# A change to a kernel

A Trainium2 kernel in Tile. Each change is traced through the code before it is run; then its result is given, and at the end why.

## The inputs

From the reference program:

~~~python
D_MODEL = 1024
BATCH = 1
SEQ = 256
DEPTH = 2
HEAD_DIM = 64
ROPE_DIM = HEAD_DIM // 4
ROPE_THETA = 500000.0
NORM_EPS = 1e-6
ATTN_SCALE = HEAD_DIM ** -0.5
NEG_INF = -1e30
FORCE_SCORE = 1e4
Q_CHUNK = 128
A_HEADS = 6
A_WIDTH = A_HEADS * HEAD_DIM
A_PATTERNS = ((128, 1), (512, 4), (2048, 16))
A_BLOCK = 128
B_HEADS = 4
B_WIDTH = B_HEADS * HEAD_DIM
CMP_BLOCK = 32
CMP_STRIDE = 16
CMP_HIDDEN = 128
SEL_BLOCK = 64
SEL_TOP = 16
WIN_SIZE = 512
WIN_BLOCK = 128
C_HEADS = 4
C_WIDTH = C_HEADS * HEAD_DIM
MOBA_BLOCK = 256
MOBA_TOP = 3
MOBA_Q_CHUNK = 64
IN_SIZES = (A_WIDTH, A_WIDTH, A_WIDTH, A_WIDTH,
            B_WIDTH, HEAD_DIM, HEAD_DIM, HEAD_DIM, HEAD_DIM, HEAD_DIM, HEAD_DIM, 3 * B_HEADS, B_WIDTH,
            C_WIDTH, C_WIDTH, C_WIDTH, C_WIDTH,
            D_MODEL, D_MODEL, D_MODEL)
IN_WIDTH = sum(IN_SIZES)
kernel_name = 'hybrid_dilated_nsa_moba_block'
_drawn_inputs = setup_inputs
def setup_inputs(seed: int = 0) -> dict:
    key = jax.random.key(seed)
    ks = jax.random.split(key, 20)
    def nrm(k, shape, fan_in):
        return jax.random.normal(k, shape, jnp.float32) * fan_in ** -0.5
    def gain(k, shape):
        return 1.0 + 0.05 * jax.random.normal(k, shape, jnp.float32)
    return {
        'x': jax.random.normal(ks[0], (BATCH, SEQ, D_MODEL), jnp.float32),
        'positions': jnp.broadcast_to(jnp.arange(SEQ, dtype=jnp.int32)[None, :], (BATCH, SEQ)),
        'norm_g': gain(ks[1], (DEPTH, D_MODEL)),
        'w_in': nrm(ks[2], (DEPTH, D_MODEL, IN_WIDTH), D_MODEL),
        'q_norm_a': gain(ks[3], (DEPTH, HEAD_DIM)),
        'k_norm_a': gain(ks[4], (DEPTH, HEAD_DIM)),
        'q_norm_b': gain(ks[5], (DEPTH, HEAD_DIM)),
        'k_norm_b': gain(ks[6], (DEPTH, HEAD_DIM)),
        'q_norm_c': gain(ks[7], (DEPTH, HEAD_DIM)),
        'k_norm_c': gain(ks[8], (DEPTH, HEAD_DIM)),
        'cmp_pos': 0.1 * jax.random.normal(ks[9], (DEPTH, CMP_BLOCK, HEAD_DIM), jnp.float32),
        'cmp_k_w1': nrm(ks[10], (DEPTH, CMP_BLOCK * HEAD_DIM, CMP_HIDDEN), CMP_BLOCK * HEAD_DIM),
        'cmp_k_w2': nrm(ks[11], (DEPTH, CMP_HIDDEN, HEAD_DIM), CMP_HIDDEN),
        'cmp_v_w1': nrm(ks[12], (DEPTH, CMP_BLOCK * HEAD_DIM, CMP_HIDDEN), CMP_BLOCK * HEAD_DIM),
        'cmp_v_w2': nrm(ks[13], (DEPTH, CMP_HIDDEN, HEAD_DIM), CMP_HIDDEN),
        'w_br_a': nrm(ks[14], (DEPTH, A_WIDTH, D_MODEL), A_WIDTH),
        'w_br_b': nrm(ks[15], (DEPTH, B_WIDTH, D_MODEL), B_WIDTH),
        'w_br_c': nrm(ks[16], (DEPTH, C_WIDTH, D_MODEL), C_WIDTH),
        'w_out': nrm(ks[17], (DEPTH, D_MODEL, D_MODEL), D_MODEL),
    }
def setup_inputs(seed=0):
    import zlib
    import numpy as np
    out = dict(_drawn_inputs(seed))
    spreads = {}
    factors = {'norm_g': 3.184,
     'q_norm_a': 8.0,
     'k_norm_a': 8.0,
     'q_norm_b': 8.0,
     'k_norm_b': 8.0,
     'q_norm_c': 8.0,
     'k_norm_c': 8.0,
     'cmp_pos': 4.378}
    for name, (base, spread) in spreads.items():
        noise = np.random.default_rng([zlib.crc32(name.encode()), seed]).standard_normal(out[name].shape)
        drawn = base * np.exp(spread * noise) if base else spread * noise
        out[name] = jnp.asarray(drawn.astype(out[name].dtype))
    for name, factor in factors.items():
        out[name] = (out[name] * factor).astype(out[name].dtype)
    return out
~~~

## The kernel

This version passes the check below. Parts that the changes do not touch are left out, as marked.

~~~python
import math
from contextlib import ExitStack
import numpy as np
import concourse.bass as bass
import concourse.tile as tile
from concourse import mybir
from concourse._compat import with_exitstack
F32 = mybir.dt.float32
F32R = mybir.dt.float32r
I32 = mybir.dt.int32
BF16 = mybir.dt.bfloat16
AF = mybir.ActivationFunctionType
ALU = mybir.AluOpType
AX = mybir.AxisListType
PSUM = bass.MemoryType.PSUM
P = 128
S = 256
D = 1024
L = 2
KT = D // P
HD = 64
EPS = 1e-6
BIG = 1e30
NCMP = 15
QA, KA, VA, ZA = 0, 384, 768, 1152
QB, KCB, VCB, GB, ZB = 1536, 1792, 1856, 2176, 2188
QC, KC, VC, ZC = 2444, 2700, 2956, 3212
GATE = 3468
C_ID, C_MC, C_MA, C_MX, C_RV, C_END = 0, 128, 512, 896, 928, 930
F_FR, F_PI, F_GN, F_PO, F_END = 0, 16, 96, 104, 106
# ... lines 31 to 45 left out
def freq_array():
    f = np.float32(500000.0) ** (-np.arange(8, dtype=np.float32) / np.float32(8))
    c = np.zeros((P, F_GN), np.float32)
    c[:, :F_PI] = np.tile(f, 2)[None]
    c[:, F_PI:] = np.repeat(np.array(inv_two_pi_parts(), np.float32), 16)[None]
    return c
WO = ((0, 3), (3, 6), (6, 8))
FIRST = [("b0", 0, 0), ("b0", 0, 1)]
def weight_blocks():
    out = []
    for l in range(L):
        def cols(key, *rs):
            for h in range(2):
                out.append(((key, l, h), [('w_in', l, 4 * h, 4 * h + 4, rs)]))
        cols("b0", (QB, QB + 320))
        cols("b1", (VCB + 64, VCB + 128), (VCB + 192, VCB + 256), (VCB + 128, VCB + 192),
             (VCB + 256, VCB + 320), (VCB, VCB + 64), (GB, GB + 12))
        cols("zb", (ZB, ZB + 256))
        for i in range(3):
            cols(f"a{i}", (QA + 384 * i, QA + 384 * i + 384))
        for i in range(2):
            cols(f"c{i}", (QC + 384 * i, QC + 384 * i + 384))
        cols("za", (ZA, ZA + 384))
        cols("zc", (ZC, ZC + 256))
        def gate(key, c0):
            for i, (k0, k1) in enumerate(WO):
                out.append(((key, l, i), [('w_in', l, k0, k1, ((c0, c0 + 512),))]))
        def branch(b, i):
            out.append((("br" + b, l, i), [('w_br_' + b, l, 0, 3 if b == "a" else 2, ((512 * i, 512 * i + 512),))]))
        for z, b in ((1, "b"), (0, "a")):
            for i in range(2):
# ... lines 77 to 82 left out
        for h in range(2):
            for i, (k0, k1) in enumerate(WO):
                out.append((("wo", l, h, i), [('w_out', l, k0, k1, ((512 * h, 512 * h + 512),))]))
    return out
def block_shape(b):
    return sum(p[3] - p[2] for p in b[1]), sum(r[1] - r[0] for r in b[1][0][4])
NPART = 5
def inv_two_pi_parts():
    from fractions import Fraction
    x = Fraction(10 ** 69, 6283185307179586476925286766559005768394338798750211641949889184615632)
    out = []
    for _ in range(NPART):
        q = Fraction(2) ** (math.floor(math.log2(float(x))) - 11)
        v = (x // q) * q
        out.append(float(v))
        x -= v
    return out
@with_exitstack
def hybrid_kernel(ctx, tc, x, fst, norm_g, rowsin, gbin, cw1, cw2, wst, cst, frq, out):
    nc = tc.nc
    V, A, G, T = nc.vector, nc.scalar, nc.gpsimd, nc.tensor
    cp = ctx.enter_context(tc.tile_pool(name="cp", bufs=1))
    wp = ctx.enter_context(tc.tile_pool(name="wp", bufs=1))
    sp = ctx.enter_context(tc.tile_pool(name="sp", bufs=2))
    ps_mm = ctx.enter_context(tc.tile_pool(name="ps_mm", bufs=3, space=PSUM))
    ps_s = ctx.enter_context(tc.tile_pool(name="ps_s", bufs=2, space=PSUM))
    ps_t = ctx.enter_context(tc.tile_pool(name="ps_t", bufs=2, space=PSUM))
    ps_o = ctx.enter_context(tc.tile_pool(name="ps_o", bufs=1, space=PSUM))
    def mmps(name):
        return ps_mm.tile([P, 512], F32, tag="mm", name=name)
    def sps(name):
        return ps_s.tile([P, 512], F32, tag="s", name=name)
    def ops(name):
        return ps_o.tile([P, 512], F32, tag="o", name=name)
    def tps(name):
        return ps_t.tile([P, 512], F32, tag="t", name=name)
    ctx.enter_context(tc.manual_schedule(engines={mybir.EngineType.PE}))
    junk_w = sp.tile([P, 512], F32, tag="f2", bufs=3, name="junk_w")
    V.memset(junk_w[:, 0:P], 1.0)
    halfneg = cp.tile([P, 16], F32, name="halfneg")
    V.memset(halfneg, -0.5)
    warm = cp.tile([P, 1], F32, name="warm")
    A.activation(warm, halfneg[:, 0:1], AF.Sin)
    xr = cp.tile([P, 2, D], F32, name="xr")
    cs = cp.tile([P, C_END], F32, name="cs")
    rows = sp.tile([44, P], F32, tag="pe", bufs=6, name="rows")
    gbc = cp.tile([P, 6, L, 16], F32, name="gbc")
    xv = x.rearrange("b (t p) d -> p (b t) d", p=P)
    fq = cp.tile([P, F_END], F32, name="fq")
    nc.scalar.dma_start(out=fq, in_=frq)
    gn, posi = fq[:, F_GN:F_GN + KT], fq[:, F_PO:F_PO + 2].bitcast(I32)
    first = [sp.tile([P, 4, S + 320], F32, tag=tg, bufs=1, name=f"first{h}") for h, tg in enumerate(("yh", "gt"))]
    GQ = {"a": 0, "b": 1, "c": 2}
    GK = {"a": 3, "b": 4, "c": 5}
    ngb = {}
    def load_ngb(l):
        ngb[l] = sp.tile([P, D], F32, tag="big4", bufs=1, name=f"ngb{l}")
        nc.sync.dma_start(out=ngb[l], in_=norm_g[l].partition_broadcast(P))
    ident = cs[:, C_ID:C_ID + P]
    def behind(d, other):
        tc.add_manual_dep(d.ins, other.ins.name, mybir.DependencyInfo(
            mybir.DependencyClass.NoSync, mybir.DependencyReason.DATA), reason="order of issue")
    AFTER = {"b1": 0, "zb": 1}
    CHUNKS = {FIRST[0]: (1, 1, 2), FIRST[1]: (2, 2)}
    HALVES = ("b0", "b1", "zb", "a0", "a1", "a2", "c0", "c1")
    xdone, xturn, xmid, xadd = {}, {}, {}, {}
    class Stream:
        def __init__(self, ahead):
            self.items, self.done, self.out, self.ahead = weight_blocks(), 0, {}, ahead
            self.dma = self.follow = None
            self.pre = []
            self.pos = {b[0]: i for i, b in enumerate(self.items)}
            self.off, o = [], 0
            for b in self.items:
                kt, n = block_shape(b)
                self.off.append(o)
                o += 0 if b[0] in FIRST else P * kt * n
        def emit(self, i):
            key = self.items[i][0]
# ... lines 162 to 164 left out
            hi = wp.tile([P, 1536], F32R, tag="hi", bufs=5, name="hi_" + nm)
            lo = wp.tile([P, 1536], F32R, tag="lo", bufs=5, name="lo_" + nm)
            hv, lv = [z[:, :m].rearrange("p (k n) -> p k n", k=kt) for z in (hi, lo)]
            self.out[key] = hv, lv
            if key in FIRST:
                st, at = first[key[2]], 0
                for c in CHUNKS[key]:
                    sl, k0 = slice(at, at + c), 4 * key[2] + at
                    self.dma = nc.sync.dma_start(out=st[:, sl], in_=fst[:, k0:k0 + c])
                    for k in range(k0, k0 + c):
                        take_xt(k)
                    self.split(key, hv[:, sl], lv[:, sl], st[:, sl, S:])
                    at += c
                return
            raw = wp.tile([P, 1536], F32, tag="raw", bufs=3, name="raw_" + nm)
            src = wst[o:o + P * m].rearrange("(p m) -> p m", p=P)
            self.dma = nc.sync.dma_start(out=raw[:, :m], in_=src)
            if self.follow is not None:
                behind(self.dma, self.follow)
                self.follow = None
            cuts = (0, kt // 2, kt) if key[0] in HALVES else (0, kt)
            for c0, c1 in zip(cuts, cuts[1:]):
                sl = slice(c0 * n, c1 * n)
                self.split(key, hi[:, sl], lo[:, sl], raw[:, sl])
        def split(self, key, hi, lo, raw):
            a = A.activation(hi, raw, AF.Copy)
            v = V.tensor_tensor(lo, raw, hi.bitcast(F32), ALU.subtract)
            if self.pre:
                behind(v, self.pre.pop(0))
            if key[0] in AFTER and key[1]:
                ready = xdone[key[1], AFTER[key[0]]]
                if key[0] == "b1":
                    ready = xmid[key[1]] if key[2] else (ready[0], xadd[key[1]])
                for d, other in zip((a, v), ready):
                    behind(d, other)
        def get(self, key):
            self.upto(self.pos[key] + 1 + self.ahead)
            return self.out[key]
        def upto(self, want):
            while self.done < min(want, len(self.items)):
                self.emit(self.done)
                self.done += 1
    ws = Stream(2)
    tb = cp.tile([P, 2, 16], F32, name="tb")
    ts = cp.tile([P, 2, 16], F32, name="ts")
    ctab = cp.tile([P, 6, L, 2, 16], F32, name="ctab")
    stab = cp.tile([P, 6, L, 2, 16], F32, name="stab")
    def rope_head():
        n = NPART * 16
        pr, rd = [sp.tile([P, 512], F32, tag="xn", bufs=3, name="rp_" + z) for z in ("pr", "rd")]
        ang, al, tu, r2, posf = [rd[:, o:o + w] for o, w in ((160, 16), (176, 16), (192, 32), (224, 32), (256, 2))]
# ... lines 216 to 230 left out
        def minus_fraction(x, y):
            V.tensor_scalar(y, x, magic, None, ALU.add)
            V.tensor_scalar(y, y, magic, None, ALU.subtract)
            return V.tensor_tensor(x, y, x, ALU.subtract)
# ... lines 235 to 247 left out
    def rope_products():
        gl = gbc.rearrange("p i l d -> p (i l) d")
        cv = ctab.rearrange("p i l t d -> p (i l) t d")
        sv = stab.rearrange("p i l t d -> p (i l) t d")
        n = 6 * L
        def mul(dst, tab, g, w):
            last = V.tensor_tensor(dst, tab.unsqueeze(1).broadcast_to([P, n, 2, w]),
                                     g.unsqueeze(2).broadcast_to([P, n, 2, w]), ALU.mult)
            return last
        mul(cv, tb, gl, 16)
        mul(sv[:, :, :, 0:8], ts[:, :, 0:8], gl[:, :, 8:16], 8)
        ws.pre.append(mul(sv[:, :, :, 8:16], ts[:, :, 8:16], gl[:, :, 0:8], 8))
    gcol = cp.tile([P, 44], F32, name="gcol")
    def gain_columns():
        for r in range(2):
            G.memset(rows[0:12, r * HD:r * HD + 16], 1.0)
        pt = tps("pt_rows")
        T.transpose(pt[:, :44], rows, ident[:44, :44])
        V.tensor_scalar(gcol[:, 0:6], pt[:, 0:6], -0.125, None, ALU.mult)
        V.tensor_copy(gcol[:, 6:44], pt[:, 6:44])
    def gvec(i, l):
        return gcol[:, 2 * i + l:2 * i + l + 1]
    def rstd(ms, n):
        G.tensor_tensor(ms, ms, halfneg[:, :n], ALU.pow)
    xhl = cp.tile([P, KT, 2, S], F32R, name="xhl")
    xh, xl = xhl[:, :, 0], xhl[:, :, 1]
    xstat = {}
    ones = cp.tile([P, P], F32, name="ones")
    V.memset(ones, 1.0)
    r0 = cp.tile([P, 3, 2], F32, name="r0")
    rB = cp.tile([P, S], F32, name="rB")
    pads = [cp.tile([P, 56], F32, name="pad0")]
    dg = sp.tile([P, D], F32, tag="big4", bufs=1, name="dg")
    def take_xt(k):
        xT = first[k // 4][:, k % 4, 0:S]
        A.activation(xh[:, k], xT, AF.Copy, scale=gn[:, k:k + 1])
        v = V.scalar_tensor_tensor(xl[:, k], xT, gn[:, k:k + 1], xh[:, k].bitcast(F32), ALU.mult, ALU.subtract)
        if k == 0:
            behind(v, rope[-1])
    def token_scales():
        ms = sp.tile([P, 2], F32, tag="nx_ss", name="ms0")
        for t in range(2):
            A.activation(dg, xr[:, t], AF.Square, scale=1.0 / 32, accum_out=ms[:, t:t + 1])
        V.tensor_scalar(r0[:, 0], ms, EPS, None, ALU.add)
        G.tensor_tensor(r0[:, 0], r0[:, 0], halfneg[:, :2], ALU.pow)
        V.tensor_scalar(r0[:, 1], r0[:, 0], 0.125, None, ALU.mult)
        V.tensor_scalar(r0[:, 2], r0[:, 0], 0.5, None, ALU.mult)
    def token_row():
        for t in range(2):
            A.activation(dg[:, t * P:(t + 1) * P], ident, AF.Copy, scale=r0[:, 0, t:t + 1])
        pt = tps("pt_rB")
        T.matmul(pt[:, :S], ones, dg[:, :S], start=True, stop=True)
        A.activation(rB, pt[:, :S], AF.Copy)
    def square_x(l, t, h):
        if (l, t) not in xstat:
            xstat[l, t] = sp.tile([P, 2], F32, tag="nx_ss", name=f"nss{l}_{t}")
        junk = sp.tile([P, 512], F32, tag="xn", bufs=3, name=f"junk{l}_{t}_{h}")
        xmid[l] = A.activation(junk, xr[:, t, h * 512:(h + 1) * 512], AF.Square, scale=1.0 / 32, accum_out=xstat[l, t][:, h:h + 1]), None
    xns = {}
    def norm_x(l, t):
        nm = f"{l}_{t}"
        ss = xstat[l, t]
        r = sp.tile([P, 1], F32, tag="nx_r", name="nr" + nm)
        V.scalar_tensor_tensor(r, ss[:, 0:1], EPS, ss[:, 1:2], ALU.add, ALU.add)
        rstd(r, 1)
        for h in range(2):
            xns[t, h] = xn = sp.tile([P, 512], F32, tag="xn", bufs=3, name=f"xn{nm}_{h}")
            sl = slice(h * 512, (h + 1) * 512)
            xmid[l] = xmid[l][0], V.scalar_tensor_tensor(xn, xr[:, t, sl], r, ngb[l][:, sl], ALU.mult, ALU.mult)
    def turn_x(l, t):
        for h in range(2):
            pt = tps(f"ptx{l}_{t}_{h}")
            for j in range(4):
                T.transpose(pt[:, j * P:(j + 1) * P], xns[t, h][:, j * P:(j + 1) * P], ident)
            pv = pt.rearrange("p (k n) -> p k n", k=4)
            dh = xh[:, 4 * h:4 * h + 4, t * P:(t + 1) * P]
            xdone[l, t] = (
                A.activation(dh, pv, AF.Copy),
                V.tensor_tensor(xl[:, 4 * h:4 * h + 4, t * P:(t + 1) * P], pv, dh.bitcast(F32), ALU.subtract))
    def proj_tok(l, key, n, t):
        pt = mmps(f"pj_{key}_{l}_{t}")
        for h in range(2):
            wh, wl = ws.get((key, l, h))
            for j in range(4):
                k = 4 * h + j
                a, b = xh[:, k, t * P:(t + 1) * P], xl[:, k, t * P:(t + 1) * P]
                T.matmul(pt[:, :n], a, wh[:, j], start=(k == 0), stop=False)
                T.matmul(pt[:, :n], a, wl[:, j], start=False, stop=False)
                T.matmul(pt[:, :n], b, wh[:, j], start=False, stop=(k == KT - 1))
            if h == 0:
                ag.step()
        return pt
    def proj_both(l, key, n):
        pts = [sps(f"pj_{key}_{l}_{t}") if (key, t) == ("b1", 1) else mmps(f"pj_{key}_{l}_{t}") for t in range(2)]
        def part(k, z, stop=False):
            w = ws.get((key, l, k // 4))[z]
            for t, pt in enumerate(pts):
                for y in (xh,) if z else (xh, xl):
                    T.matmul(pt[:, :n], y[:, k, t * P:(t + 1) * P], w[:, k % 4], start=(k == 0 and y is xh and not z),
                             stop=stop)
        for k in range(KT):
            part(k, 0)
            if k:
                part(k - 1, 1)
        part(KT - 1, 1, True)
        return pts
    def proj_feat(l, key, f0, nf, nm):
        w = [ws.get((key, l, h)) for h in range(2)]
        pts = []
        for f in range(nf):
            fs = slice((f0 + f) * P, (f0 + f + 1) * P)
            pt = ((sps, tps)[f] if (l, key) == (0, "zb") else mmps)(nm + f"_{f}")
            for k in range(KT):
                wh, wl = w[k // 4]
                T.matmul(pt, wh[:, k % 4, fs], xhl[:, k].rearrange("p i s -> p (i s)"), start=(k == 0), stop=False)
                T.matmul(pt[:, 0:S], wl[:, k % 4, fs], xh[:, k], start=False, stop=(k == KT - 1))
            if f == 0:
                ag.step()
            pts.append(pt)
        return pts
    def norm_rope(l, t, ps, segs, nm):
        n = sum(s[1] for s in segs)
        sq = sp.tile([P, 6, HD + 1], F32, tag="xn", bufs=3, name="sq" + nm)[:, :n]
        V.memset(sq[:, :, HD:], EPS)
        A.activation(sq[:, :, 0:HD], ps.rearrange("p (h d) -> p h d", d=HD), AF.Square,
                     scale=0.125 if l else r0[:, 1, t:t + 1])
        r = sp.tile([P, 6], F32, tag="qr", name="qr" + nm)
        V.tensor_reduce(r[:, :n], sq, AX.X, ALU.add)
        rstd(r[:, :n], n)
        qn = sp.tile([P, 6, HD], F32, tag="qn", bufs=4, name="qn" + nm)
        pv, rv = ps.rearrange("p (h d) -> p h d", d=HD), r[:, :n].unsqueeze(2).broadcast_to([P, n, HD])
        if l:
            V.tensor_tensor(qn[:, :n], pv, rv, ALU.mult)
        else:
            V.scalar_tensor_tensor(qn[:, :n], pv, r0[:, 0, t:t + 1], rv, ALU.mult, ALU.mult)
        E = G
        ra = sp.tile([P, 6, 16], F32, tag="ra", bufs=1, name="ra" + nm)
        rb = sp.tile([P, 6, 16], F32, tag="rb", name="rb" + nm)
        for h0, hn, gi in segs:
            hs = slice(h0, h0 + hn)
            E.tensor_tensor(ra[:, hs], qn[:, hs, 0:16],
                            ctab[:, gi, l, t].unsqueeze(1).broadcast_to([P, hn, 16]), ALU.mult)
            for o in (0, 8):
                E.tensor_tensor(rb[:, hs, o:o + 8], qn[:, hs, 8 - o:16 - o],
                                stab[:, gi, l, t, o:o + 8].unsqueeze(1).broadcast_to([P, hn, 8]), ALU.mult)
        E.tensor_tensor(qn[:, :n, 0:16], ra[:, :n], rb[:, :n], ALU.add)
        return qn
    def plain(l, t):
        return 1.0 if l else r0[:, 0, t:t + 1]
    def half(l, t):
        return 0.5 if l else r0[:, 2, t:t + 1]
    SLS = (slice(0, 128), slice(128, 384))
    class Unit:
        def __init__(self, nm, qT, kT, vv, mask, po, prow, gate=None, first=True, last=True, pre=0, extra=None):
            self.__dict__.update(locals())
        def score(self, t):
            if t == 0:
                self.st = sps("s_" + self.nm)
            c1 = self.pre + 128
            o, n = (0, c1) if t == 0 else (c1, self.pre + 256)
            T.matmul(self.st[:, o:o + n], self.qT[:, t * P:(t + 1) * P], self.kT[:, 0:n], start=True, stop=True)
        def soft(self):
            st, nm, c1 = self.st, self.nm, self.pre + 128
            m = sp.tile([P, 2], F32, tag="m", bufs=6, name="m_" + nm)
            den = sp.tile([P, 2], F32, tag="den", bufs=6, name="den_" + nm)
            pe = sp.tile([P, 384], F32, tag="pe", bufs=6, name="pe_" + nm)
# ... lines 414 to 421 left out
            r = sp.tile([P, 2], F32, tag="r", bufs=6, name="r_" + nm)
# ... lines 423 to 428 left out
        def turn(self):
            pt = tps("pt_" + self.nm)
            for i in range(3):
                T.transpose(pt[:, i * P:(i + 1) * P], self.pe[:, i * P:(i + 1) * P], ident)
            self.pT = self.pe
            A.activation(self.pT, pt[:, :384], AF.Copy)
        def value(self, kt):
            o = self.po()[self.prow:self.prow + 64]
            if kt == 0:
                T.matmul(o[:, 0:256], self.vv(0), self.pT[:, 0:256], start=self.first, stop=False)
            else:
                T.matmul(o[:, 128:256], self.vv(1), self.pT[:, 256:384], start=False, stop=self.last)
    def pair(units):
        def scores():
            for t in range(2):
                for u in units:
                    u.score(t)
            for u in units:
                u.soft()
        def values():
            for kt in range(2):
                for u in units:
                    u.value(kt)
        return [scores] + [u.turn for u in units] + [values]
    class Agenda:
        def __init__(self):
            self.at, self.half, self.due = 0, 0, {}
        def add(self, later, f, rank=0):
            self.due.setdefault(self.at + later, []).append((rank, f))
        def step(self):
            at = self.at if self.half else self.at - 0.5
            for _, f in sorted(self.due.pop(at, []), key=lambda z: z[0]):
                f()
            self.at += self.half
            self.half = 1 - self.half
        def end(self):
            if not self.half:
                self.step()
            self.step()
    ag = Agenda()
    mC, mA = cs[:, C_MC:C_MC + 384], cs[:, C_MA:C_MA + 384]
    cw = {}
    def load_compress(l):
        w1t = sp.tile([P, 2, 16, P], F32, tag="gt", bufs=1, name=f"w1l{l}")
        w2t = sp.tile([HD, 2, 3, HD], F32, tag="w2", bufs=1, name=f"w2l{l}")
        for i in range(2):
            behind(nc.sync.dma_start(out=w1t[:, i], in_=cw1[l, :, i]), ws.dma)
        behind(nc.sync.dma_start(out=w2t, in_=cw2[l]), ws.dma)
        cw[l] = w1t, w2t
    for l in range(L):
        LN = f"l{l}"
        qTb = sp.tile([P, 2, S], F32, tag="qTb", bufs=1, name="qTb" + LN)
        kTb = sp.tile([P, 2, 16 + S], F32, tag="kTb", bufs=1, name="kTb" + LN)
        G.memset(kTb[:, 0, NCMP:16], 0.0)
        kc2 = sp.tile([P, 2, P], F32, tag="kc2", bufs=1, name="kc2" + LN)
        vb = sp.tile([P, 2, 2, HD], F32, tag="vb", bufs=1, name="vb" + LN)
        gs = sp.tile([P, 2, 3, 4], F32, tag="gs", bufs=1, name="gs" + LN)
        vct = sp.tile([NCMP, HD], F32, tag="vct", bufs=1, name="vct" + LN)
        silz = sp.tile([P, 7, S], F32, tag="silz", bufs=1, name="silz" + LN)
        if l == 0:
            pads.append(sp.tile([P, 8], F32, tag="pad1", bufs=1, name="pad1"))
        ogt = [sp.tile([P, 2, n, S], F32R, tag=tg, bufs=1, name=f"og{n}{tg}{LN}")
               for n, tg in ((3, "oga"), (2, "ogb"))]
        where = [(0, 0), (0, 1), (0, 2), (1, 0), (1, 1), (2, 0), (2, 1)]
        def b0(t, pj=None):
            pj = proj_tok(l, "b0", 320, t) if pj is None else pj
            qn = norm_rope(l, t, pj[:, :320], ((0, 4, GQ["b"]), (4, 1, GK["b"])), f"b0{LN}{t}")
            G.tensor_copy(qn[:, 5], qn[:, 4])
            def post():
                pt = tps(f"ptqb{LN}{t}")
                for h in (4, 0, 2):
                    T.transpose(pt[:, h * HD:h * HD + P], qn[:, h:h + 2], ident)
                pv = pt[:, 256:384].rearrange("p (m r) -> p m r", r=2)
                for r in range(2):
                    rs = slice(r * HD, (r + 1) * HD)
                    V.tensor_scalar(kc2[rs, 0, t * HD:(t + 1) * HD], pv[rs, :, r], gvec(GK["b"], l)[rs], None, ALU.mult)
                V.tensor_scalar(qTb[:, :, t * P:(t + 1) * P], pt[:, 0:256].rearrange("p (h n) -> p h n", h=2),
                                gvec(GQ["b"], l), None, ALU.mult)
            return post
        def b1(t, pj=None):
            pj = proj_tok(l, "b1", 332, t) if pj is None else pj
            qn = norm_rope(l, t, pj[:, :128], ((0, 2, GK["b"]),), f"b1{LN}{t}")
            G.tensor_copy(qn[:, 2:6].rearrange("p (i r) d -> p i r d", r=2),
                          qn[:, 0:2].unsqueeze(2).broadcast_to([P, 2, 2, HD]))
            A.activation(vb[:, t].rearrange("p i d -> p (i d)"), pj[:, 128:256], AF.Copy, scale=plain(l, t))
            vcd = sp.tile([P, 2, HD], F32, tag="vcd", bufs=2, name=f"vcd{LN}{t}")
            for i in range(2):
                A.activation(vcd[:, i], pj[:, 256:320], AF.Copy, scale=plain(l, t))
            A.activation(gs[:, t].rearrange("p k h -> p (k h)"), pj[:, 320:332], AF.Tanh, scale=half(l, t))
            def post():
                pt = tps(f"ptkb{LN}{t}")
                T.transpose(pt[:, 256:384], vcd.rearrange("p h d -> p (h d)"), ident)
                for i in range(2):
                    T.transpose(pt[:, i * P:(i + 1) * P], qn[:, 2 + 2 * i:4 + 2 * i], ident)
                pv = pt[:, 256:384].rearrange("p (m r) -> p m r", r=2)
                for r in range(2):
                    rs = slice(r * HD, (r + 1) * HD)
                    V.tensor_copy(kc2[rs, 1, t * HD:(t + 1) * HD], pv[rs, :, r])
                V.tensor_scalar(kTb[:, :, 16 + t * P:16 + (t + 1) * P], pt[:, 0:256].rearrange("p (h n) -> p h n", h=2),
                                gvec(GK["b"], l), None, ALU.mult)
                if t == 1:
                    V.tensor_scalar(gs, gs, 1.0, None, ALU.add)
                    V.tensor_scalar(gs[:, :, 1:3], gs[:, :, 1:3], 0.5, None, ALU.mult)
            return post
        def compress():
            hold = {}
            def blocks():
                bl = sp.tile([P, 2, 16, 16], F32, tag="big4", bufs=1, name="bl" + LN)
                pc = gcol[:, 12 + 16 * l:28 + 16 * l]
                for i in range(2):
                    src = kc2[:, i].rearrange("p (c j) -> p j c", j=8)
                    for hf in range(2):
                        V.tensor_tensor(bl[:, i, 8 * hf:8 * hf + 8, 0:NCMP], src[:, :, hf:hf + NCMP],
                                        pc[:, 8 * hf:8 * hf + 8].unsqueeze(2).broadcast_to([P, 8, NCMP]), ALU.add)
                hold["bl"] = bl
                hold["ph"] = ops("ph" + LN)
                V.memset(hold["ph"][:, 0:HD], 0.0)
            def hidden():
                w1t = cw[l][0]
                bl, ph = hold["bl"], hold["ph"]
                for j in range(16):
                    for q in range(4):
                        T.matmul(ph[32 * q:32 * q + NCMP, 0:HD], bl[:, q // 2, j, 0:NCMP],
                                 w1t[:, q // 2, j, q % 2 * HD:q % 2 * HD + HD], start=(j == 0), stop=(j == 15))
                th = sp.tile([P, HD], F32, tag="cth", bufs=1, name="cth" + LN)
                A.activation(th, ph[:, 0:HD], AF.Tanh, scale=0.5)
                V.scalar_tensor_tensor(th, th, 1.0, ph[:, 0:HD], ALU.add, ALU.mult)
                hold["hh"] = th
            def turn():
                ph = ops("pht" + LN)
                T.transpose(ph[:HD, 0:P], hold["hh"], ident)
                ht = sp.tile([HD, P], F32, tag="cht", bufs=1, name="cht" + LN)
                V.tensor_scalar(ht, ph[:HD, 0:P], 0.5, None, ALU.mult)
                hold["ht"] = ht.rearrange("p (q c) -> p q c", c=32)[:, :, 0:NCMP]
            def result():
                ht, w2t = hold["ht"], cw[l][1]
                p2 = ops("p2" + LN)
                for q in range(2):
                    T.matmul(p2[:, 0:NCMP], w2t[:, q, 0:2].rearrange("p a d -> p (a d)"), ht[:, q],
                             start=(q == 0), stop=(q == 1))
                for q in range(2):
                    T.matmul(p2[:NCMP, HD:P], ht[:, 2 + q], w2t[:, q, 2], start=(q == 0), stop=(q == 1))
                V.tensor_copy(kTb[:, 0, 0:NCMP], p2[:, 0:NCMP])
                V.tensor_copy(vct, p2[:NCMP, HD:P])
            return [blocks, hidden, turn, result]
        pcT = sp.tile([NCMP, 4, S], F32, tag="big4", bufs=1, name="pcT" + LN)
        s1s = {}
        def cmp_scores(h, sc):
            pr, hp = h // 2, h % 2
            if pr not in s1s:
                s1s[pr] = sp.tile([P, 2, 2, NCMP], F32, tag="s1", bufs=2, name=f"s1{pr}{LN}")
            V.tensor_tensor(s1s[pr][:, :, hp], sc, cs[:, C_MX:C_MX + 32].rearrange("p (t c) -> p t c", t=2)[:, :, 0:NCMP],
                            ALU.add)
        def cmp_soft(pr):
            s1 = s1s[pr]
            hs = slice(2 * pr, 2 * pr + 2)
            m1 = sp.tile([P, 2, 2], F32, tag="m1", name=f"m1{pr}{LN}")
            m1b = m1.unsqueeze(3).broadcast_to([P, 2, 2, NCMP])
            V.tensor_reduce(m1, s1, AX.X, ALU.min)
            V.tensor_tensor(s1, s1, m1b, ALU.subtract)
            A.activation(s1, s1, AF.Exp, scale=-1.0)
            V.tensor_reduce(m1, s1, AX.X, ALU.add)
            V.reciprocal(m1, m1)
            V.tensor_tensor(m1, m1, gs[:, :, 0, hs], ALU.mult)
            V.tensor_tensor(m1, m1, cs[:, C_RV:C_RV + 2].unsqueeze(2).broadcast_to([P, 2, 2]), ALU.mult)
            V.tensor_tensor(s1, s1, m1b, ALU.mult)
        def cmp_turn(pr):
            s1 = s1s[pr]
            pt = tps(f"ptc{pr}{LN}")
            for hp in range(2):
                for t in range(2):
                    T.transpose(pt[:NCMP, (2 * hp + t) * P:(2 * hp + t + 1) * P], s1[:, t, hp], ident)
            A.activation(pcT[:, 2 * pr:2 * pr + 2].rearrange("p h s -> p (h s)"), pt[:NCMP], AF.Copy)
        def qk_branch(br, nh, tag, size):
            np_ = nh // 2
            al = sp.tile([P, size], F32, tag=tag, bufs=1, name=f"qkv{br}{LN}")
            n = np_ * S
            qT, kT = [al[:, i * n:(i + 1) * n].rearrange("p (a s) -> p a s", s=S) for i in range(2)]
            vt = al[:, 2 * n:3 * n].rearrange("p (t c) -> p t c", t=2)
            kinds = [("q", h) for h in range(nh)] + [("k", h) for h in range(nh)]
            first_qn = []
            def block(b, t):
                heads = kinds[6 * b:6 * b + 6]
                nv = 6 - len(heads)
                pj = proj_tok(l, f"{br}{b}", 384, t)
                ts_ = slice(t * P, (t + 1) * P)
                if nv:
                    v0 = (6 * b + len(heads) - 2 * nh) * HD
                    A.activation(vt[:, t, v0:v0 + nv * HD], pj[:, len(heads) * HD:384], AF.Copy, scale=plain(l, t))
                if not heads:
                    return None
                segs = []
                for ty, gi in (("q", GQ[br]), ("k", GK[br])):
                    ix = [i for i, z in enumerate(heads) if z[0] == ty]
                    if ix:
                        segs.append((ix[0], len(ix), gi))
                qn = norm_rope(l, t, pj[:, :len(heads) * HD], segs, f"{br}{b}{LN}{t}")
                def post_pair():
                    if t == 0:
                        return
                    pt = tps(f"ptq{br}{b}{LN}")
                    for t_, z in ((0, first_qn[0]), (1, qn)):
                        T.transpose(pt[:, t_ * P:(t_ + 1) * P], z[:, 0:2], ident)
                    ty, hh_ = heads[0]
                    A.activation((qT if ty == "q" else kT)[:, hh_ // 2], pt[:, 0:S], AF.Copy, scale=gvec(segs[0][2], l))
                if len(heads) == 2:
                    if t == 0:
                        first_qn.append(qn)
                    return post_pair
                def post():
                    pt = tps(f"ptq{br}{b}{LN}{t}")
                    for i in range(len(heads) // 2):
                        T.transpose(pt[:, i * P:(i + 1) * P], qn[:, 2 * i:2 * i + 2], ident)
                    for h0, hn, gi in segs:
                        ty, hh_ = heads[h0]
                        dst = (qT if ty == "q" else kT)[:, hh_ // 2:(hh_ + hn) // 2, ts_]
                        A.activation(dst, pt[:, h0 * HD:(h0 + hn) * HD].rearrange("p (h n) -> p h n", n=P),
                                     AF.Copy, scale=gvec(gi, l))
                return post
            return (qT, kT, vt), [(lambda b=b, t=t: block(b, t)) for b in range(3 * nh // 6) for t in range(2)]
        def z_feat(key, f, nf, i):
            pts = proj_feat(l, key, f, nf, f"pz{key}{f}{LN}")
            pz = sp.tile([P, 2 * S], F32, tag="f2", bufs=3, name=f"zs{key}{f}{LN}")[:, :nf * S]
            for j, pt in enumerate(pts):
                zj = pz[:, j * S:(j + 1) * S]
                A.activation(zj, pt[:, S:2 * S], AF.Copy)
                V.tensor_tensor(zj, pt[:, 0:S], zj, ALU.add)
            if l == 0:
                G.tensor_tensor(pz.rearrange("p (f s) -> p f s", s=S), pz.rearrange("p (f s) -> p f s", s=S),
                                rB.unsqueeze(1).broadcast_to([P, nf, S]), ALU.mult)
            tz = sp.tile([P, 2 * S], F32, tag="f2", bufs=3, name=f"tz{key}{f}{LN}")
            A.activation(tz[:, :nf * S], pz, AF.Tanh, scale=0.5)
            V.scalar_tensor_tensor(silz[:, i:i + nf].rearrange("p f s -> p (f s)"), tz[:, :nf * S], 1.0, pz,
                                   ALU.add, ALU.mult)
        def gate_tok(key, dst):
            pg = {}
            def part(i):
                wh, wl = ws.get((key, l, i))
                for t in range(2):
                    if i == 0:
                        pg[t] = mmps(f"pg{key}{t}{LN}")
                    for k in range(*WO[i]):
                        a, b = xh[:, k, t * P:(t + 1) * P], xl[:, k, t * P:(t + 1) * P]
                        w = k - WO[i][0]
                        T.matmul(pg[t], a, wh[:, w], start=(k == 0), stop=False)
                        T.matmul(pg[t], a, wl[:, w], start=False, stop=False)
                        T.matmul(pg[t], b, wh[:, w], start=False, stop=(k == KT - 1))
                    if i == 2:
                        A.activation(dst()[:, t], pg[t], AF.Tanh, scale=half(l, t))
                    if t == 0:
                        ag.step()
            return [lambda i=i: part(i) for i in range(3)]
        def finish(po, i):
            og = sp.tile([P, 2 * S], F32, tag="f2", bufs=3, name=f"og{i}{LN}")[:, :S]
            V.tensor_tensor(og, po[:, 0:S], silz[:, i], ALU.mult)
            b, k = where[i]
            A.activation(ogt[b][:, 0, k], og, AF.Copy)
            V.tensor_tensor(ogt[b][:, 1, k], og, ogt[b][:, 0, k].bitcast(F32), ALU.subtract)
        def pair_out(nm):
            hold = []
            def get():
                if not hold:
                    hold.append(ops(nm))
                return hold[0]
            return get
        def attn_b():
            out_ = []
            both = pair_out(f"pob{LN}")
            for i in (1, 0):
                for pr in range(2):
                    po = lambda pr=pr: both()[:, pr * S:(pr + 1) * S]
                    pre = 0 if i else 16
                    st = pair([Unit(f"b{h}{i}{LN}", qTb[h % 2 * HD:h % 2 * HD + HD, pr],
                                    kTb[h % 2 * HD:h % 2 * HD + HD, i, 16 - pre:], lambda kt, i=i: vb[:, kt, i], mC,
                                    po, h % 2 * HD, gate=gs[:, :, 1 + i, h], first=(i == 1 and pr == 0), last=False,
                                    pre=pre, extra=None if i else (lambda sc, h=h: cmp_scores(h, sc)))
                               for h in (2 * pr, 2 * pr + 1)])
                    if i == 0:
                        def s0(f=st[0], pr=pr):
                            f()
                            cmp_soft(pr)
                        def s2(f=st[-1], po=po, pr=pr):
                            f()
                            for hq in range(2):
                                T.matmul(po()[hq * HD:hq * HD + HD, 0:S], vct, pcT[:, 2 * pr + hq],
                                         start=False, stop=(pr == 1))
                            if pr:
                                for q in range(2):
                                    finish(both()[:, q * S:(q + 1) * S], 3 + q)
                        st = [s0] + st[1:3] + [lambda pr=pr: cmp_turn(pr), s2]
                    out_.append(st)
            return out_
        def attn(br, qkv, nh, mask, f0):
            qT, kT, vt = qkv
            out_ = []
            for pr in range(nh // 2):
                po = pair_out(f"po{br}{pr}{LN}")
                st = pair([Unit(f"{br}{h}{LN}", qT[h % 2 * HD:h % 2 * HD + HD, pr], kT[h % 2 * HD:h % 2 * HD + HD, pr],
                                lambda kt, h=h: vt[:, kt, h * HD:(h + 1) * HD], mask, po, h % 2 * HD)
                           for h in (2 * pr, 2 * pr + 1)])
                def end(f=st[-1], po=po, pr=pr):
                    f()
                    finish(po(), f0 + pr)
                out_.append(st[:-1] + [end])
            return out_
        ag.__init__()
        def piece(fill, due=None):
            post = fill()
            if post is not None:
                ag.add(due - ag.at, post)
            ag.end()
        def task(start, st, lags):
            later = start - ag.at
            ag.add(later, st[0], 3)
            for lag, f in zip(lags, st[1:]):
                ag.add(later + lag, f, 2 if f is st[-1] else 1)
        def zb():
            z_feat("zb", 0, 2, 3)
        if l == 0:
            junk = tps("junk")
            for _ in range(9):
                T.matmul(junk[:, 0:P], junk_w[:, 0:P], junk_w[:, 0:P], start=True, stop=True)
            ws.ahead = 0
            rope = rope_head()
            pjs0 = proj_both(0, "b0", 320)
            rope_tables(*rope[:-1])
            ws.upto(4)
            for o, i in ((xr, xv), (cs, cst), (gbc.rearrange("p a b c -> p (a b c)"), gbin.partition_broadcast(P)),
                         (rows, rowsin)):
                d = nc.sync.dma_start(out=o, in_=i)
                behind(d, ws.follow or ws.dma)
                ws.follow = d
            rope_products()
            token_scales()
            ws.ahead = 2
            posts0 = [b0(t, pjs0[t]) for t in range(2)]
            pjs = proj_both(0, "b1", 332)
            gain_columns()
            ag.add(4, lambda: [f() for f in posts0])
            ag.end()
            token_row()
            posts1 = [b1(t, pjs[t]) for t in range(2)]
            ag.add(4.5, lambda: [f() for f in posts1])
            ag.end()
            piece(zb)
        else:
            piece(lambda: b0(0), 4.5)
            ws.ahead = 0
            piece(lambda: b1(0), 5.5)
            ws.ahead = 2
            turn_x(l, 1)
            piece(lambda: b0(1), 4.5)
            piece(lambda: b1(1), 5.5)
            piece(zb)
        qkv_a, blocks_a = qk_branch("a", 6, "yh", 2304)
        qkv_c, blocks_c = qk_branch("c", 4, "yl", 2048)
        begin = 7
        tb_ = attn_b()
        for n_, f in zip((-1, 0, 2, 3), compress()):
            ag.add(begin + n_ - ag.at, f)
        for n_, st in zip((0, 2, 4, 6), tb_):
            task(begin + n_, st, (3, 4, 4, 6) if len(st) == 5 else (3, 3, 5))
        begin += 9
        for n_, st in enumerate(attn("a", qkv_a, 6, mA, 0) + attn("c", qkv_c, 4, mC, 5)):
            task(begin + 2 * n_, st, (2, 2, 4))
        for i, f in enumerate(blocks_a + blocks_c):
            piece(f, (9, 9, 11, 11, None, None, 19, 19, 16, 16)[i])
            if (l, i) == (0, 0):
                load_compress(0)
        for f in (lambda: z_feat("za", 0, 2, 0), lambda: z_feat("za", 2, 1, 2), lambda: z_feat("zc", 0, 2, 5)):
            piece(f)
        gt = sp.tile([P, 8, 512], F32, tag="gt", bufs=1, name="gt" + LN)
        ogt.append(sp.tile([P, 2, 2, S], F32R, tag="qTb", bufs=1, name=f"ogc{LN}"))
        def turn_y(yt, j, t):
            def go():
                pt = tps(f"pty{j}{t}{LN}")
                for i in range(4):
                    T.transpose(pt[:, i * P:(i + 1) * P], yt[:, i * P:(i + 1) * P], ident)
                pv = pt.rearrange("p (k n) -> p k n", k=4)
                y2 = yh[:, 4 * j:4 * j + 4, t * P:(t + 1) * P]
                A.activation(y2, pv, AF.Copy, scale=0.25)
                V.scalar_tensor_tensor(yl[:, 4 * j:4 * j + 4, t * P:(t + 1) * P], pv, 0.25, y2.bitcast(F32),
                                       ALU.mult, ALU.subtract)
            return go
        def gate(b, j):
            for part in gate_tok(f"g{b}{j}", lambda: gt[:, 4 + 2 * j:6 + 2 * j]):
                piece(part)
        def branch(b, j, t):
            bi, nk = {"a": (0, 3), "b": (1, 2), "c": (2, 2)}[b]
            wh, wl = ws.get(("br" + b, l, j))
            pu = mmps(f"pu{b}{j}{t}{LN}")
            for k in range(nk):
                gh, gl = [ogt[bi][:, z, k, t * P:(t + 1) * P] for z in range(2)]
                T.matmul(pu, gh, wh[:, k], start=(k == 0), stop=False)
                T.matmul(pu, gh, wl[:, k], start=False, stop=False)
                T.matmul(pu, gl, wh[:, k], start=False, stop=(k == nk - 1))
            y = gt[:, 2 * j + t]
            if b == "b":
                V.scalar_tensor_tensor(y, gt[:, 4 + 2 * j + t], 1.0, pu, ALU.add, ALU.mult)
                return
            ut = sp.tile([P, 512], F32, tag="f2", bufs=3, name=f"ut{b}{j}{t}{LN}")
            V.scalar_tensor_tensor(ut, gt[:, 4 + 2 * j + t], 1.0, pu, ALU.add, ALU.mult)
            V.tensor_tensor(y, y, ut, ALU.add)
        for b in "ba":
            for j in range(2):
                gate(b, j)
            for j in range(2):
                for t in range(2):
                    branch(b, j, t)
        yh = yl = None
        turns = []
        for j in range(2):
            gate("c", j)
            if yh is None:
                assert not ag.due, sorted(ag.due)
                yh = sp.tile([P, KT, S], F32R, tag="yh", bufs=1, name="yh" + LN)
                yl = sp.tile([P, KT, S], F32R, tag="yl", bufs=1, name="yl" + LN)
            for t in range(2):
                branch("c", j, t)
                turns.append(turn_y(gt[:, 2 * j + t], j, t))
            if j == 0:
                ag.add(0, turns.pop(0))
                ag.add(0, turns.pop(0))
        def out_part(pw, h, t, k0, k1):
            ts_ = slice(t * P, (t + 1) * P)
            for k in range(k0, k1):
                i = 0 if k < 3 else 1 if k < 6 else 2
                wh, wl = ws.get(("wo", l, h, i))
                w = k - WO[i][0]
                T.matmul(pw, yh[:, k, ts_], wh[:, w], start=(k == 0), stop=False)
                T.matmul(pw, yh[:, k, ts_], wl[:, w], start=False, stop=False)
                T.matmul(pw, yl[:, k, ts_], wh[:, w], start=False, stop=(k == KT - 1))
# ... lines 861 to 890 left out
def kernel(**inputs):
# ... lines 892 to 894 left out
    gains = np.stack([a[k] for k in ('q_norm_a', 'q_norm_b', 'q_norm_c', 'k_norm_a', 'k_norm_b', 'k_norm_c')])
    def block(pieces):
        blk = []
        for name, l, k0, k1, ranges in pieces:
            w = a[name][l].reshape(-1, P, a[name].shape[2])[k0:k1]
            blk.append(np.concatenate([w[:, :, c0:c1] for c0, c1 in ranges], axis=2))
        return np.concatenate(blk).transpose(1, 0, 2)
# ... lines 902 to 920 left out
    for name, v in ins.items():
        v = np.ascontiguousarray(v)
        arrays[f"in_{name}"] = v
        args.append(nc.dram_tensor(f"in_{name}", v.shape, mybir.dt.from_np(v.dtype), kind="ExternalInput").ap())
    args.append(nc.dram_tensor("out_0", (1, S, D), F32, kind="ExternalOutput").ap())
# ... lines 926 to 930 left out
~~~

## The check

Each version is built for the chip and then run in the instruction-level simulator with its race detector on. The run must end, and the outputs must be finite and agree with the reference within bounds. A version can fail by a data race, a semaphore race, a deadlock, NaN or inf, wrong values, a read of memory that it has not written, or a refusal by the build. The simulator fills memory that was never written with NaN and refuses most reads of bytes that still belong to an earlier tile. Tile gives a tile its slot at its first write; tiles of one tag take their slots in the order in which the code first writes them, while other ready work may be reordered; a deadlock over slots is found when the kernel is built. The race detector takes semaphore waits and drains, with what follows from them, as order. Queue order serves between TensorE's matmuls and transposes, except in the row-tile case below; on another engine it does not order a compute instruction's write after an earlier compute instruction's read, whatever the distance. It also counts as data races, when nothing orders them, two engines on one PSUM bank and 32-partition quadrant, reads included; two matmuls from different row tiles of one tiling mode into one bank and quadrant; and two Pool instructions in which different Q7 cores both read or both write the same 16 partitions, the cores being counted from each operand's start partition. A wait on an engine's compute instruction covers its earlier compute instructions. Most reads of SBUF or PSUM bytes last written under another tensor's name are refused, padding included.

## Change 1, to the kernel above

~~~diff
--- before.py
+++ after.py
@@ -61,10 +61,10 @@
         cols("b1", (VCB + 64, VCB + 128), (VCB + 192, VCB + 256), (VCB + 128, VCB + 192),
              (VCB + 256, VCB + 320), (VCB, VCB + 64), (GB, GB + 12))
         cols("zb", (ZB, ZB + 256))
-        for i in range(3):
-            cols(f"a{i}", (QA + 384 * i, QA + 384 * i + 384))
-        for i in range(2):
-            cols(f"c{i}", (QC + 384 * i, QC + 384 * i + 384))
+        for b, rs in enumerate((((QA, QA + 384), (VA, VA + 128)), ((KA, KA + 384), (VA + 128, VA + 256)),
+                                ((QC, QC + 384), (VA + 256, VA + 384)), ((QC + 384, QC + 768),))):
+            for i, (k0, k1) in enumerate(WO):
+                out.append(((f"x{b}", l, i), [('w_in', l, k0, k1, rs)]))
         cols("za", (ZA, ZA + 384))
         cols("zc", (ZC, ZC + 256))
         def gate(key, c0):
@@ -144,7 +144,7 @@
             mybir.DependencyClass.NoSync, mybir.DependencyReason.DATA), reason="order of issue")
     AFTER = {"b1": 0, "zb": 1}
     CHUNKS = {FIRST[0]: (1, 1, 2), FIRST[1]: (2, 2)}
-    HALVES = ("b0", "b1", "zb", "a0", "a1", "a2", "c0", "c1")
+    HALVES = ("b0", "b1", "zb", "x0", "x1", "x2", "x3")
     xdone, xturn, xmid, xadd = {}, {}, {}, {}
     class Stream:
         def __init__(self, ahead):
@@ -326,16 +326,15 @@
                 V.tensor_tensor(xl[:, 4 * h:4 * h + 4, t * P:(t + 1) * P], pv, dh.bitcast(F32), ALU.subtract))
     def proj_tok(l, key, n, t):
         pt = mmps(f"pj_{key}_{l}_{t}")
-        for h in range(2):
-            wh, wl = ws.get((key, l, h))
-            for j in range(4):
-                k = 4 * h + j
+        for i, (k0, k1) in enumerate(WO if key[0] == "x" else ((0, 4), (4, 8))):
+            wh, wl = ws.get((key, l, i))
+            for k in range(k0, k1):
                 a, b = xh[:, k, t * P:(t + 1) * P], xl[:, k, t * P:(t + 1) * P]
-                T.matmul(pt[:, :n], a, wh[:, j], start=(k == 0), stop=False)
-                T.matmul(pt[:, :n], a, wl[:, j], start=False, stop=False)
-                T.matmul(pt[:, :n], b, wh[:, j], start=False, stop=(k == KT - 1))
-            if h == 0:
-                ag.step()
+                T.matmul(pt[:, :n], a, wh[:, k - k0], start=(k == 0), stop=False)
+                T.matmul(pt[:, :n], a, wl[:, k - k0], start=False, stop=False)
+                T.matmul(pt[:, :n], b, wh[:, k - k0], start=False, stop=(k == KT - 1))
+                if k == 3:
+                    ag.step()
         return pt
     def proj_both(l, key, n):
         pts = [sps(f"pj_{key}_{l}_{t}") if (key, t) == ("b1", 1) else mmps(f"pj_{key}_{l}_{t}") for t in range(2)]
@@ -599,38 +598,35 @@
                 for t in range(2):
                     T.transpose(pt[:NCMP, (2 * hp + t) * P:(2 * hp + t + 1) * P], s1[:, t, hp], ident)
             A.activation(pcT[:, 2 * pr:2 * pr + 2].rearrange("p h s -> p (h s)"), pt[:NCMP], AF.Copy)
-        def qk_branch(br, nh, tag, size):
-            np_ = nh // 2
+        def qkv_tiles(br, nh, tag, size):
             al = sp.tile([P, size], F32, tag=tag, bufs=1, name=f"qkv{br}{LN}")
-            n = np_ * S
+            n = nh // 2 * S
             qT, kT = [al[:, i * n:(i + 1) * n].rearrange("p (a s) -> p a s", s=S) for i in range(2)]
-            vt = al[:, 2 * n:3 * n].rearrange("p (t c) -> p t c", t=2)
-            kinds = [("q", h) for h in range(nh)] + [("k", h) for h in range(nh)]
+            return qT, kT, al[:, 2 * n:3 * n].rearrange("p (t c) -> p t c", t=2)
+        XB = (("a", [("q", h) for h in range(6)], "a", 0, 2), ("a", [("k", h) for h in range(6)], "a", 2, 2),
+              ("c", [("q", h) for h in range(4)] + [("k", 0), ("k", 1)], "a", 4, 2), ("c", [("k", 2), ("k", 3)], "c", 0, 4))
+        def qk_blocks(tiles):
             first_qn = []
             def block(b, t):
-                heads = kinds[6 * b:6 * b + 6]
-                nv = 6 - len(heads)
-                pj = proj_tok(l, f"{br}{b}", 384, t)
+                br, heads, vbr, v0, nv = XB[b]
+                n = len(heads) * HD
+                pj = proj_tok(l, f"x{b}", n + nv * HD, t)
                 ts_ = slice(t * P, (t + 1) * P)
-                if nv:
-                    v0 = (6 * b + len(heads) - 2 * nh) * HD
-                    A.activation(vt[:, t, v0:v0 + nv * HD], pj[:, len(heads) * HD:384], AF.Copy, scale=plain(l, t))
-                if not heads:
-                    return None
+                qT, kT, _ = tiles[br]
+                A.activation(tiles[vbr][2][:, t, v0 * HD:(v0 + nv) * HD], pj[:, n:n + nv * HD], AF.Copy, scale=plain(l, t))
                 segs = []
                 for ty, gi in (("q", GQ[br]), ("k", GK[br])):
                     ix = [i for i, z in enumerate(heads) if z[0] == ty]
                     if ix:
                         segs.append((ix[0], len(ix), gi))
-                qn = norm_rope(l, t, pj[:, :len(heads) * HD], segs, f"{br}{b}{LN}{t}")
+                qn = norm_rope(l, t, pj[:, :n], segs, f"x{b}{LN}{t}")
                 def post_pair():
                     if t == 0:
                         return
                     pt = tps(f"ptq{br}{b}{LN}")
                     for t_, z in ((0, first_qn[0]), (1, qn)):
                         T.transpose(pt[:, t_ * P:(t_ + 1) * P], z[:, 0:2], ident)
-                    ty, hh_ = heads[0]
-                    A.activation((qT if ty == "q" else kT)[:, hh_ // 2], pt[:, 0:S], AF.Copy, scale=gvec(segs[0][2], l))
+                    A.activation(kT[:, heads[0][1] // 2], pt[:, 0:S], AF.Copy, scale=gvec(segs[0][2], l))
                 if len(heads) == 2:
                     if t == 0:
                         first_qn.append(qn)
@@ -645,7 +641,7 @@
                         A.activation(dst, pt[:, h0 * HD:(h0 + hn) * HD].rearrange("p (h n) -> p h n", n=P),
                                      AF.Copy, scale=gvec(gi, l))
                 return post
-            return (qT, kT, vt), [(lambda b=b, t=t: block(b, t)) for b in range(3 * nh // 6) for t in range(2)]
+            return [(lambda b=b, t=t: block(b, t)) for b in range(4) for t in range(2)]
         def z_feat(key, f, nf, i):
             pts = proj_feat(l, key, f, nf, f"pz{key}{f}{LN}")
             pz = sp.tile([P, 2 * S], F32, tag="f2", bufs=3, name=f"zs{key}{f}{LN}")[:, :nf * S]
@@ -780,9 +776,9 @@
             piece(lambda: b0(1), 4.5)
             piece(lambda: b1(1), 5.5)
             piece(zb)
-        qkv_a, blocks_a = qk_branch("a", 6, "yh", 2304)
-        qkv_c, blocks_c = qk_branch("c", 4, "yl", 2048)
-        begin = 7
+        qkv_a = qkv_tiles("a", 6, "yh", 2304)
+        qkv_c = qkv_tiles("c", 4, "yl", 2048)
+        begin = 7 if l else 6
         tb_ = attn_b()
         for n_, f in zip((-1, 0, 2, 3), compress()):
             ag.add(begin + n_ - ag.at, f)
@@ -791,8 +787,8 @@
         begin += 9
         for n_, st in enumerate(attn("a", qkv_a, 6, mA, 0) + attn("c", qkv_c, 4, mC, 5)):
             task(begin + 2 * n_, st, (2, 2, 4))
-        for i, f in enumerate(blocks_a + blocks_c):
-            piece(f, (9, 9, 11, 11, None, None, 19, 19, 16, 16)[i])
+        for i, f in enumerate(qk_blocks({"a": qkv_a, "c": qkv_c})):
+            piece(f, ((9, 9, 11, 11, 13, 13, 16, 16) if l else (6, 6, 8, 8, 10, 10, 12, 12))[i])
             if (l, i) == (0, 0):
                 load_compress(0)
         for f in (lambda: z_feat("za", 0, 2, 0), lambda: z_feat("za", 2, 1, 2), lambda: z_feat("zc", 0, 2, 5)):
~~~

### Trace

1. The hunks in order.
   - `weight_blocks`: keys `a0..a2`, `c0`, `c1` (two blocks each) become `x0..x3`, three blocks each, cut by `WO`.
   - `HALVES`: the new keys get two split steps.
   - `proj_tok`: loops over `WO` for x keys and steps the agenda at k == 3. It touches the `mm` tag and `hi`/`lo`.
   - `qk_branch` is split into `qkv_tiles` and `qk_blocks` with table `XB`. It touches tags `yh`, `yl`, `qn` and `t`.
   - `begin = 7 if l else 6`: agenda times of compress and attention.
   - Block loop: 8 pieces instead of 10, with new due times per layer.

2. Weight shapes. x0, x1 and x2 are 384 + 128 = 512 columns; `WO` gives 3, 3 and 2 k-tiles, so at most 3*512 = 1536 elements, exactly the width of `raw`, `hi` and `lo`. x3 is 384 columns, 1152 elements. With kt = 3 the cuts are (0, 1, 3); with kt = 2, (0, 1, 2). All slices are nonempty. Lines inside `emit` and `kernel` are left out and are not relied on.

3. Column contents. x0 holds the six q heads of a and `VA..VA+128`, v heads 0 and 1; `XB` says v0 = 0, nv = 2. x1 adds v heads 2 and 3, x2 adds 4 and 5. QC to QC+384 is four q heads and k0, k1. QC+384 to QC+768 is k2, k3 and four v heads, matching `"c", 0, 4`. Each output is 512 or 384 fp32 columns, within one 2 KiB bank, as the Trainium skill's PSUM page requires. Every v column is written once per t.

4. Weight slots. Can t = 1 find block p overwritten? At t = 0, i = 2, `get` with ahead 2 emits up to p+4, so p..p+4 occupy the five `hi` slots. At t = 1 no new block is asked for. The next key's first get emits p+5 into p's slot, after t = 1 has read p in code order. These five blocks fit the five slots.

5. Accumulation. `start=(k == 0)` occurs once, in the first `WO` part; the stop is at k = 7. `if k == 3` fires once for both splits: (0,4) at its end, (3,6) at its beginning. The agenda functions called there use other PSUM tiles, so the open group is undisturbed.

6. `qn` has four slots. In layer 0 the order is b0_0, b0_1, b1_0, b1_1, x0_0, x0_1, x1_0, ... Can x1_0 starve? Its projection is piece 5 and its slot is b1_0's, released by the post at 5.5, in the middle of piece 6. The three `mm` slots let PE reach that point: x1_0 holds one and x1_1 another, while x0_1 was released after the posts at 4. x2_0 (piece 7) takes x0_0's slot, freed at 6. x3_0 (piece 9) takes x1_0's, freed at 8. No cycle appears.

7. Agenda numbers for layer 0. `ag.__init__()` sets at = 0, half = 0. `ag.add(4, ...)` puts posts0 at 4. `ag.end()` pops -0.5 and 0, leaving at = 1. `ag.add(4.5, ...)` then puts posts1 at 5.5. The next `ag.end()` gives at = 2, and `piece(zb)` gives at = 3. `proj_both` has no step. Blocks now run at 3..10.

8. Compress times. `zip((-1, 0, 2, 3), compress())` with `ag.add(begin + n_ - ag.at, f)` gives, for begin = 6, `blocks` at 5, `hidden` at 6, `turn` at 8 and `result` at 9. Are the inputs of `blocks` written by 5? It loops `for i in range(2)` with `src = kc2[:, i]`. `kc2[rs, 0, ...]` is written in b0's `post`, due 4. `kc2[rs, 1, ...]` is written only in b1's `post` (`V.tensor_copy(kc2[rs, 1, t * HD:(t + 1) * HD], pv[rs, :, r])`), due 5.5.

9. Which is popped first? In piece 5 (`x1`, t = 0) the half step pops 4.5 and the full step in `end` pops `at = self.at` = 5, calling `blocks`. The half step of piece 6 pops 6 - 0.5 = 5.5, calling posts1. So the code issues the i = 1 adds of `blocks` before anything has written `kc2[:, 1]`. With the old begin = 7, `blocks` fell at 6, after 5.5. Ranks do not help, since they sort only within one due value.

10. Could some other line supply those bytes? `kc2` is a fresh layer-0 tile, tag `kc2`, bufs 1; no memset touches it. Its only writers are the two posts. Dependencies follow the traced accesses, so a write traced after the read orders only behind the read. In layer 0 the V `tensor_tensor` into `bl[:, 1, ...]` therefore reads 128 columns no instruction has written, on every schedule.

11. Layer 1: begin = 7 puts `blocks` at 6, and b1's posts are due 5.5 for both t. That order holds.

12. Remaining times. Layer-0 window scores start at 6, after kTb and qTb at 5.5 and 4. Posts of x0..x3 at 6, 8, 10, 12 precede a's scores at 15 and c's at 21. The last b `finish` is at 12 + 6 = 18, before branch b at at = 20. The last a finish is at 23, before 26. The last c finish is at 27, before the assertion at at = 29. In layer 1 these are 19 before 22, 24 before 28 and 28 before 31. The `ogc` tile takes qTb's slot at its first write, at 25 in layer 0, after the last qTb score at 12. All hold.

13. Weighing: the regrouped weights, slots and accumulation are consistent. The one fault is the layer-0 compress start moved to 5 while its V-side input arrives at 5.5. It is met on every schedule, in `blocks`, as a read of never-written `kc2[:, 1]`. NaN would follow in `bl`, but the unwritten read comes first. The forecast is a failed check by that read.

Verdict before the run: it reads memory that it has not written, or goes out of bounds (chance of passing: 3 in 100).

### Result

The version read memory that it had not written, or went out of bounds.

~~~text
RuntimeError: Attempt to read data for sbuf tensor kc2l0_107 (id: 28) accessed memory that's uninitialized
~~~

## Trying a fix

Step 9 found it: `kc2l0_107` is layer 0's `kc2`, read by `blocks` at 5 ahead of posts1 at 5.5. A repair must put `blocks` after posts1 yet before `hidden` at 6; 5.5 does so without giving up `begin` 6.

~~~diff
--- before.py
+++ after.py
@@ -781,5 +781,5 @@
         begin = 7 if l else 6
         tb_ = attn_b()
-        for n_, f in zip((-1, 0, 2, 3), compress()):
+        for n_, f in zip((-1 if l else -0.5, 0, 2, 3), compress()):
             ag.add(begin + n_ - ag.at, f)
         for n_, st in zip((0, 2, 4, 6), tb_):
~~~

In layer 0 `blocks` joins posts1 under 5.5, both with rank 0; the sort is stable and posts1 was added first, so both halves of `kc2` are written before the read. `hidden` follows at 6, after `load_compress(0)`. The PSUM tile `ph` is filled only by V at 5.5, and the later `o` tiles keep their times. The remaining risk is a late read among the regrouped blocks, which the first fault hid; the trace shows none. Chance of passing: 86 in 100.

The patched version passed the check.

The run confirms that `blocks` at 5.5, behind posts1, removes the unwritten read, and the check met no other fault; the patched version was not run on a chip. This cures the fault and keeps `begin` 6 and the regrouped blocks. It gives up half a unit of agenda time, one call of `step`, of the earlier start of `blocks`. Basing all four compress stages on 7 in layer 0 is another place to mend; `result` would then fall at 10, before the rank 3 scores there.

## Why change 1 failed

The deciding rule comes from the code's issue order and the message: Tile orders a read only behind writes traced before it, so a writer issued later protects nothing. Before the change, layer 0's `begin = 7` placed `blocks` at 6, after the b1 posts. A chip would be harmed too: the adds would take leftover SBUF bytes into the compressed values (not run).

The trace in hindsight. The forecast was right, and by the real cause. Steps 7 to 10 decided it. One count in step 10 is off: "reads 128 columns". Each add reads 8 × `NCMP` = 120 columns, and only the two `hf` slices together cover 128. The finding is unaffected. The patched version supports the closed doubts on weight slots and the `qn` ring, since those lines and the times of the posts are unchanged there. No second fault was named, and none showed. Step 2 set aside the left-out lines of `emit` and `kernel`.

To carry over. When a change moves an agenda's start time, convert every relative `add` to its absolute due time, in each layer's branch separately, and check that each consumer still pops after all writers of every slice it reads.
